# A change to a kernel

A Trainium2 kernel in raw Bass. Each change is traced through the code before it is run; then its result is given, and at the end why.

## The inputs

From the reference program:

~~~python
D_MODEL = 2048
BATCH = 1
SEQ = 512
DEPTH = 1
HEAD_DIM = 64
RWKV_WIDTH = 3 * D_MODEL // 8
POOL_WIDTH = D_MODEL // 4
SB_WIDTH = D_MODEL - RWKV_WIDTH - POOL_WIDTH
D_MIX = RWKV_WIDTH + POOL_WIDTH + SB_WIDTH
RWKV_HEADS = RWKV_WIDTH // HEAD_DIM
SB_HEADS = SB_WIDTH // HEAD_DIM
DECAY_RANK = 64
ICLR_RANK = 64
POOL_WINDOWS = (2, 4, 8, 16)
POOL_GROUPS = len(POOL_WINDOWS)
POOL_GROUP_WIDTH = POOL_WIDTH // POOL_GROUPS
SB_BLOCK = 128
RMS_EPS = 1e-6
GN_EPS = 64e-5
A_COLS = 4 * RWKV_WIDTH + DECAY_RANK + ICLR_RANK
B_COLS = 2 * POOL_WIDTH
C_COLS = 4 * SB_WIDTH
IN_COLS = A_COLS + B_COLS + C_COLS
_first_inputs = first_inputs
_narrow_inputs = first_inputs
DEPTH_2 = 2
CHUNK = 64
N_LEFT_CHUNKS = 8
BAND = (N_LEFT_CHUNKS + 1) * CHUNK
A_HEADS = 16
A_HEAD_DIM = 64
A_WIDTH = A_HEADS * A_HEAD_DIM
MAX_REL = 128
N_REL = 2 * MAX_REL + 1
S5_WIDTH = D_MODEL // 2
S5_GROUP = 16
S5_GROUPS = S5_WIDTH // S5_GROUP
S5_STATE = 64
DT_MIN = 0.001
DT_MAX = 0.1
EPS = 1e-6
def setup_inputs(seed=0):
    out = dict(first_inputs(seed))
    for name, value in second_inputs(seed + 1).items():
        if name != "x":
            out[name + "_2"] = value
    return out
def setup_inputs(seed=0):
    import zlib
    import numpy as np
    out = dict(_drawn_inputs(seed))
    spreads = {}
    factors = {'k_k': 7.946,
     'norm_even_g_2': 8.0,
     'w_in_even_2': 8.0,
     'rel_bias_2': 8.0,
     's5_lambda_re_2': 64.0,
     's5_lambda_im_2': 64.0,
     's5_log_dt_2': 64.0,
     's5_b_re_2': 64.0,
     's5_b_im_2': 64.0,
     's5_c_re_2': 64.0,
     's5_c_im_2': 64.0,
     's5_d_2': 8.0,
     'w_glu_2': 8.0,
     'b_glu_2': 30.462,
     'w_out_even_2': 8.0,
     'norm_odd_g_2': 8.0,
     'w_in_odd_2': 8.0,
     'b_forget_2': 8.0,
     'w_out_odd_2': 8.0}
    for name, (base, spread) in spreads.items():
        noise = np.random.default_rng([zlib.crc32(name.encode()), seed]).standard_normal(out[name].shape)
        drawn = base * np.exp(spread * noise) if base else spread * noise
        out[name] = __import__('jax').numpy.asarray(drawn.astype(out[name].dtype))
    for name, factor in factors.items():
        out[name] = (out[name] * factor).astype(out[name].dtype)
    return out
~~~

## The kernel

This version passes the check below. Parts that the changes do not touch are left out, as marked.

~~~python
from contextlib import ExitStack
import numpy as np
import concourse.bass as bass
from concourse import mybir
F32 = mybir.dt.float32
F32R = mybir.dt.float32r
I32 = mybir.dt.int32
ACT = mybir.ActivationFunctionType
ALU = mybir.AluOpType
AX = mybir.AxisListType
P = 128
T = 512
TB = T // P
D = 2048
KT = D // P
HK = KT // 2
RW_PAIRS, POOL_GROUPS, SB_PAIRS, EV_PAIRS, ODD_HEADS = 6, 4, 6, 8, 16
N_WDAD = 0
# ... lines 19 to 30 left out
N_TILES = N_OUT3 + KT
# ... lines 32 to 34 left out
PRM_G = 0
# ... lines 36 to 45 left out
PRM_BGLU = PRM_SD + 8
PRM_BF = PRM_BGLU + 8
PRM_COLS = PRM_BF + 1
# ... lines 49 to 85 left out
def slots(arena, first, count=1):
    return arena[:, first * T:(first + count) * T]
class Order:
    def __init__(self, eng, sem, base=0):
        self.eng, self.sem, self.base, self.turn, self.per, self.k = eng, sem, base, 0, 0, 0
    def loop(self, turn, per):
        self.turn, self.per, self.k = turn, per, 0
    def check(self):
        assert self.k == self.per, f"{self.k} increments, not {self.per}"
    def done(self, ins):
        ins.then_inc(self.sem, 1)
        self.k += 1
        return self.turn * self.per + (self.base + self.k)
    def then(self, ins):
        self.eng.wait_ge(self.sem, self.done(ins))
class Steps:
    def __init__(self, sem, names):
        self.sem, self.names = sem, names.split()
# ... lines 104 to 114 left out
    def wait_before(self, eng, unit):
        if not (isinstance(unit, int) and unit == 0):
            eng.wait_ge(self.sem, unit * len(self.names))
def build_program(nc, stream, x, params, consts, rel_bias, lora, pool_w, s5_b, s5_c, out):
    with ExitStack() as ctx:
        def sb(name, shape, dt=F32):
            return ctx.enter_context(nc.sbuf_tensor(name, shape, dt))
        def sem(name):
            return ctx.enter_context(nc.semaphore(name))
        act_hi = sb("act_hi", [P, KT, T], F32R)
        act_lo = sb("act_lo", [P, KT, T], F32R)
        mix = sb("mix", [P, KT * T])
        raw = sb("raw", [P, 2, HK, P])
        w_hi = sb("w_hi", [P, 4, HK, P], F32R)
        w_lo = sb("w_lo", [P, 4, HK, P], F32R)
        arena = sb("arena", [P, 30 * T])
        ident = sb("ident", [P, P])
        head_ones = sb("head_ones", [P, P])
        ones = sb("ones", [P, P])
        prm = sb("prm", [P, PRM_COLS])
# ... lines 135 to 142 stand in the diff
        evac_act = sem("evac_act")
# ... lines 144 to 152 stand in the diff
        norm_acc = sem("norm_acc")
        norm_mm = sem("norm_mm")
        norm_root = sem("norm_root")
        norm_rstd = sem("norm_rstd")
        norm_t = sem("norm_t")
        norm_hi = sem("norm_hi")
        norm_lo = sem("norm_lo")
        mix_hi = sem("mix_hi")
        mix_lo = sem("mix_lo")
        met = sem("met")
# ... lines 163 to 189 left out
        out_stored = sem("out_stored")
        block = ctx.enter_context(nc.Block())
        def meet(eng, k):
            eng.drain().then_inc(met, 1)
# ... lines 194 to 209 stand in the diff
        def gemm(pe, n, par, free=None, act_ready=None, halves=(0, 1), outputs=1):
            for h in halves:
                if h == 0 or outputs == 2:
                    if free is not None:
# ... lines 214 to 217 left out
                for j in range(HK):
                    kt = j if outputs == 2 else HK * h + j
                    if act_ready is not None and (outputs == 1 or h == 0):
                        pe.wait_ge(act_ready[0], act_ready[1] + kt + 1)
                    dst = ps[:, bank, :]
                    first = kt == 0
                    last = kt == (HK - 1 if outputs == 2 else KT - 1)
                    pe.matmul(dst, w_hi[:, slot, j, :], act_hi[:, kt, :], start=first, stop=False)
                    pe.matmul(dst, w_lo[:, slot, j, :], act_hi[:, kt, :], start=False, stop=False)
# ... lines 227 to 233 stand in the diff
                pe.wait_ge(ready, count + kt + 1)
                for tile in (n, n + 1):
                    dst, slot = ps[:, tile % 2, :], 2 * (tile % 2) + h
                    a = pe.matmul(dst, w_hi[:, slot, j, :], act_hi[:, kt, :], start=kt == 0, stop=False)
                    pe.matmul(dst, w_lo[:, slot, j, :], act_hi[:, kt, :], start=False, stop=False)
                    b = pe.matmul(dst, w_hi[:, slot, j, :], act_lo[:, kt, :], start=False, stop=kt == KT - 1)
                    if tile == n and j == HK - 1:
                        b.then_inc(pe_half, 1)
# ... lines 242 to 247 stand in the diff
        norm_in = [slots(arena, 16 + j) for j in range(4)]
        res_in = [slots(arena, 22), slots(arena, 23)]
# ... lines 250 to 265 stand in the diff
            gemm_two(pe, n0, mix_lo, KT * layer)
            with pe.Fori(1, KT // 2) as two:
                ft = two * 2
                for j in range(2):
                    gemm(pe, ft + (n0 + j), (n0 + j) % 2, free=(evac_dve, ft + (KT * layer + j - 1)))
            norm_tensor(pe, layer + 1)
        def out_vector(dve, layer, n0):
            def pair(ft):
                for j in range(2):
                    dve.wait_ge(res_loaded[j], ft * 8 + (16 * 8 * layer + 16))
                    dve.wait_ge(pe_half, ft * 2 + (2 * (n0 + j) + 2))
                    nc.vector.tensor_tensor(mix_tile(ft + j), ps[:, (n0 + j) % 2, :], res_in[j],
                                            ALU.add).then_inc(evac_dve, 1)
                    if j or not isinstance(ft, int):
                        accumulate(dve, layer + 1, ft + (j - 1), 1 - j)
            pair(0)
            with dve.Fori(1, KT // 2) as two:
                pair(two * 2)
            accumulate(dve, layer + 1, KT - 1, 1)
        def res_load(act, ft, j):
            return act.dma_start(res_in[j], residual[bass.ds(ft, 1), :, :].rearrange("a p t -> (a p) t"))
        def res_store(act, ft):
# ... lines 288 to 298 stand in the diff
                if more:
                    cast(act, ft * 2 + 2 * (n0 + j + 2), (2 * (n0 + j)) % 4)
                act.wait_ge(evac_dve, ft + (KT * layer + j + 1))
                square(act, layer + 1, ft + j, j)
                if not last_layer:
                    res_store(act, ft + j).then_inc(res_stored, 16)
                if more:
                    cast(act, ft * 2 + (2 * (n0 + j + 2) + 1), (2 * (n0 + j) + 1) % 4)
# ... lines 307 to 309 left out
            with act.Fori(1, KT // 2 - 1) as two:
                ft = two * 2
                for j in range(2):
                    tile(ft, j)
                    res_load(act, ft + 2 + j, j).then_inc(res_loaded[j], 16)
# ... lines 315 to 321 stand in the diff
                nc.scalar.activation(act_hi[:, bass.ds(ft, 1), :].rearrange("p a t -> p (a t)"),
                                     mix_tile(ft), ACT.Copy).then_inc(mix_hi, 1)
        def mix_split_vector(dve, layer):
            with dve.Fori(0, KT) as ft:
                dve.wait_ge(mix_hi, ft + (KT * layer + 1))
                nc.vector.tensor_tensor(act_lo[:, bass.ds(ft, 1), :].rearrange("p a t -> p (a t)"),
                                        mix_tile(ft),
# ... lines 329 to 335 stand in the diff
                return
# ... lines 337 to 349 stand in the diff
                        if norm == 3:
                            dve.wait_ge(out_turned, ft + (j - 3))
                        else:
                            dve.wait_ge(norm_lo, ft + (KT * norm + j - 3))
                    nc.vector.scalar_tensor_tensor(
                        out=norm_in[j], in0=mix_tile(ft + j), scalar=prm[:, bass.ds(ft + (PRM_G + KT * norm + j), 1)],
                        in1=rstd, op0=ALU.mult, op1=ALU.mult).then_inc(norm_t, 1)
            four_tiles(0)
            with dve.Fori(1, KT // 4) as four:
                four_tiles(four * 4)
        def norm_gpsimd(pool, norm):
            for ft in range(KT):
                pool.wait_ge(norm_hi, KT * norm + ft + 1)
# ... lines 363 to 409 stand in the diff
        pl_sum = [slots(arena, 4), slots(arena, 5)]
        pl_in = slots(arena, 6)
        pl_out = slots(arena, 7)
# ... lines 413 to 422 left out
        def pool_scalar(act):
# ... lines 424 to 426 left out
            for g in range(POOL_GROUPS):
# ... lines 428 to 430 left out
                taken(act, n, n % 2, lambda: nc.scalar.activation(pl_raw, ps[:, n % 2, :], ACT.Copy))
# ... lines 432 to 435 left out
        def pool_vector(dve):
            order = Order(dve, pl_dve)
            dve.wait_ge(pl_const, 32)
            for g in range(POOL_GROUPS):
# ... lines 440 to 454 left out
                nc.vector.tensor_tensor(pl_in, mean, pl_raw, ALU.subtract).then_inc(pl_d, 1)
# ... lines 456 to 531 left out
        def sb_scalar(act):
# ... lines 533 to 540 left out
            def unit(u, more):
# ... lines 542 to 544 left out
                nc.scalar.activation(sb_rt[0], ps[:, 6, :], ACT.Sqrt, bias=eps[:, 0:1],
                                     scale=1.0).then_inc(sb_root, 1)
                act.wait_ge(sb_sum, u * 2 + 2)
                nc.scalar.activation(sb_rt[1], ps[:, 7, :], ACT.Sqrt, bias=eps[:, 1:2],
                                     scale=1.0 / 64).then_inc(sb_root, 1)
# ... lines 550 to 555 left out
                nc.scalar.activation(sb_vt, ps[:, 7, :], ACT.Copy).then_inc(sb_vn, 1)
                for hd in range(2):
# ... lines 558 to 570 left out
                    nc.scalar.activation(sb_l_, sb_l_, ACT.Ln, bias=eps[:, 3:4]).then_inc(sb_l, 1)
# ... lines 572 to 579 left out
            def squares(u):
# ... lines 581 to 583 left out
                nc.scalar.activation(sq_q, sb_q, ACT.Square).then_inc(sb_sq, 1)
                nc.scalar.activation(sq_k, sb_k, ACT.Square).then_inc(sb_sq, 1)
# ... lines 586 to 593 left out
        def sb_vector(dve):
            dve.wait_ge(sb_const, 16)
            order = Order(dve, sb_dve)
            def unit(u):
# ... lines 598 to 627 left out
                nc.vector.tensor_tensor(mix_tile(u + 10), ps[:, 5, :], sb_gate, ALU.mult).then_inc(sb_mix, 1)
# ... lines 629 to 654 left out
        def spare(i, count=1):
# ... lines 656 to 683 left out
        def over_blocks(view, width, count=BH):
# ... lines 685 to 692 left out
        def rwkv_tensor(pe):
            A, V, S = rw_act, rw_dve, rw_pe
            def unit(u, more):
# ... lines 696 to 698 left out
                def fill(count):
# ... lines 700 to 702 left out
                    for step in steps:
                        j, kt = step // KT, step % KT
# ... lines 705 to 734 left out
                def turn(bank, name, block):
                    for g in range(NB):
                        mm = pe.transpose(ps[:, bank, g * P:(g + 1) * P], block(g), ident[:])
                    S.mark(mm, name)
# ... lines 739 to 866 left out
        def rwkv_scalar(act):
# ... lines 868 to 871 left out
            def load_up(u):
                act.dma_start(rw_up[:], lora[bass.ds(u, 1), :, :].rearrange("a p c -> (a p) c")).then_inc(
# ... lines 874 to 881 left out
            def unit(u, more):
# ... lines 883 to 888 left out
                def evac(j):
                    if more:
                        par = (N_RWKV + j) % 2
                        act.wait_ge(pe_half, (n + j) * 2 + 2)
                        nc.scalar.activation(rw_raw[j], ps[:, par, :], ACT.Copy).then_inc(evac_act, 1)
# ... lines 894 to 905 left out
                A.mark(nc.scalar.activation(rw_pprev, rw_pprev, ACT.Exp, scale=-DECAY), "pprev")
                S.wait(act, "kksum", u)
                A.mark(nc.scalar.activation(rw_sq, ps[:, 4, :], ACT.Sqrt), "kkroot")
                cast_next(0, 0)
                S.wait(act, "t_v", u)
                A.mark(nc.scalar.activation(rw_vn, blocks(ps[:, 6, :]), ACT.Copy), "n_v")
# ... lines 912 to 915 left out
                A.mark(nc.scalar.activation(rw_kdn, blocks(ps[:, 7, :]), ACT.Copy), "n_kd")
                S.wait(act, "t_kq", u)
                A.mark(nc.scalar.activation(
                    rw_km[:, :, :, 0, :], ps[:, 2, :].rearrange("p (g e c) -> p e g c", g=NB, e=2),
                    ACT.Copy), "n_kq")
                S.wait(act, "t_b", u)
                A.mark(nc.scalar.activation(rw_bn, blocks(ps[:, 3, :]), ACT.Copy), "n_b")
                for lv in range(1, LEVELS):
                    S.wait(act, f"u{lv}", u)
                    if lv == 5:
                        S.wait(act, "mv", u)
                        A.mark(nc.scalar.activation(
                            rw_km[:, :, :, 1, :], ps[:, 5, :].rearrange("p (e g c) -> p e g c", g=NB, e=2),
                            ACT.Copy), "mv")
                    A.mark(nc.scalar.activation(rw_u, heads_blocks(ps[:, 2, :]), ACT.Copy), f"u{lv}")
                    if lv == 1:
                        cast_next(1, 0)
                for e in range(2):
                    S.wait(act, f"gh{e}", u)
                    A.mark(nc.scalar.activation(rw_gh[e], blocks(ps[:, 6 + e, :]), ACT.Copy), f"gh{e}")
# ... lines 936 to 939 left out
                A.mark(nc.scalar.activation(by_parity(rw_y), parity_banks(6), ACT.Copy), "yown")
# ... lines 941 to 944 left out
                A.mark(nc.scalar.activation(rw_ysq, rw_yc, ACT.Square), "ysq")
                S.wait(act, "var", u)
                A.mark(nc.scalar.activation(rw_vr, ps[:, 7, :], ACT.Sqrt, bias=eps[:, 2:3],
                                            scale=1.0 / 64), "vroot")
# ... lines 949 to 952 left out
                A.wait(act, "gs", u)
                evac(3)
                cast_next(3, 1)
# ... lines 956 to 961 stand in the diff
            unit(RW_PAIRS - 1, False)
        def rwkv_vector(dve):
            A, V, S = rw_act, rw_dve, rw_pe
# ... lines 965 to 967 left out
            def shifted(dst, src, mu, tmp, then):
                then(tt(tmp[:, 1:T], src[:, 0:T - 1], src[:, 1:T], ALU.subtract), 0)
                then(ts(tmp[:, 0:1], src[:, 0:1], -1.0, None, ALU.mult), 1)
                then(stt(out=dst, in0=tmp, scalar=mu, in1=src, op0=ALU.mult, op1=ALU.add), 2)
            dve.wait_ge(evac_act, 1)
            shifted(rw_tw, slots(arena, 29), prm[:, PRM_MU_WDAD:PRM_MU_WDAD + 1], slots(arena, 9),
                    lambda ins, _: order.then(ins))
            tt(rw_fold[:], ident[:, 0:CHUNK], ident[:, CHUNK:P], ALU.add).then_inc(rw_folded, 1)
# ... lines 976 to 985 left out
            def unit(u, more=True):
# ... lines 987 to 993 left out
                then(tt(rw_pprev, rw_cs, rw_sg, ALU.subtract), "csp")
                A.wait(dve, "a", u)
                then(ts(rw_tmp, rw_a, 1.0, rw_col(u, RW_KA), ALU.subtract, ALU.mult), "t")
# ... lines 997 to 1007 left out
                then(nc.vector.reciprocal(rw_sq, rw_sq), "kkrec")
# ... lines 1009 to 1073 left out
                then(nc.vector.reciprocal(rw_vr, rw_vr), "vrec")
                then(stt(out=rw_yc, in0=rw_yc, scalar=rw_col(u, RW_GNG), in1=rw_vr, op0=ALU.mult,
                         op1=ALU.mult), "yn")
                then(stt(out=rw_yc, in0=rw_yc, scalar=rw_col(u, RW_GNB), in1=rw_bon, op0=ALU.add,
                         op1=ALU.add), "ynb")
                A.wait(dve, "gs", u)
                then(tt(mix_tile(u), rw_yc, rw_gate, ALU.mult), "mix")
# ... lines 1081 to 1086 stand in the diff
            unit(RW_PAIRS - 1, more=False)
        at_q_in, at_k_in, at_v_in, at_gate = (slots(arena, j) for j in range(4))
        at_q, at_k, at_v = (slots(arena, 4 + j) for j in range(3))
        at_p = slots(arena, 7, 4).rearrange("p (b k) -> p b k", b=TB)
# ... lines 1091 to 1094 left out
        at_st = sb("at_st", [P, 3, TB])
# ... lines 1096 to 1104 left out
        class Attention:
            def __init__(self, name, layer, n0, units, heads, shift, tile0, scale):
                self.layer, self.n0, self.units, self.heads, self.shift = layer, n0, units, heads, shift
                self.tile0, self.scale = tile0, scale
                hs = range(heads)
                self.pe = Steps(sem(name + "_pe"), "vt " + " ".join(f"s{h} tp{h} pv{h}" for h in hs))
                self.act = Steps(sem(name + "_act"), "vn " + " ".join(
                    " ".join(f"e{h}_{b}" for b in range(TB)) + f" pt{h}" for h in hs))
                self.dve = Steps(sem(name + "_dve"), "qc kc nc " + " ".join(
                    f"diag{h} " + " ".join(f"mx{h}_{b}" for b in range(TB)) + f" rec{h} "
                    + " ".join(f"sc{h}_{b}" for b in range(TB)) for h in hs) + " mix")
        odd = Attention("od", 2, N_ODD, ODD_HEADS, 1, 28, 0, float(P) ** -0.5)
        def attention_tensor(pe, at):
            A, V, S = at.act, at.dve, at.pe
            width = P // at.heads
            def unit(u, more):
# ... lines 1121 to 1127 left out
                for b in range(TB):
                    mm = pe.transpose(ps[:, 7, b * P:(b + 1) * P], at_v_in[:, b * P:(b + 1) * P], ident[:])
                S.mark(mm, "vt")
                for h in range(at.heads):
                    rows = slice(width * h, width * h + width)
# ... lines 1133 to 1169 left out
        def attention_scalar(act, at):
            A, V, S = at.act, at.dve, at.pe
            def take(u, j):
                par = (at.n0 + j) % 2
                src = ps[:, par, :]
# ... lines 1175 to 1181 left out
            def unit(u, more):
                A.start(u)
                def fill(j):
                    if more:
                        if j < 2:
                            V.wait(act, "qc" if j == 0 else "kc", u)
                        if j == 3:
                            V.wait(act, "mix", u)
# ... lines 1190 to 1193 left out
                for h in range(at.heads):
                    if h:
                        S.wait(act, f"tp{h - 1}", u)
                    for b in range(TB):
                        V.wait(act, f"mx{h}_{b}", u)
                        A.mark(nc.scalar.activation(
                            at_p[:, b, 0:(b + 1) * P], ps[:, 2 + b, 0:(b + 1) * P], ACT.Exp,
                            bias=at_st[:, 0, b:b + 1], accum_out=at_st[:, 1, b:b + 1]), f"e{h}_{b}")
# ... lines 1202 to 1246 left out
                V.mark(tt(mix_tile(u + at.tile0), ps[:, 6, :], at_gate, ALU.mult), "mix")
# ... lines 1248 to 1272 left out
        def even_tensor(pe):
# ... lines 1274 to 1317 left out
            def turn(u):
                pe.wait_ge(evac_act, u * 2 + (N_EVEN + 1 - EV_LAST))
                for b in range(TB):
                    mm = pe.transpose(ps[:, 7, b * P:(b + 1) * P], ev_v_in[:, b * P:(b + 1) * P], ident[:])
                mm.then_inc(ev_turned, 1)
# ... lines 1323 to 1331 left out
        def even_scalar(act):
# ... lines 1333 to 1341 left out
            def unit(u, j, more):
# ... lines 1343 to 1349 left out
                for h in range(2):
                    for b in EV_ORDER:
                        V.wait(act, f"mx{h}_{b or 2}", u)
                        c, o, w = ev_block(h, b), ev_place(h, b), (b + 1) * P
                        A.mark(nc.scalar.activation(ev_p[:, o:o + w], psf[:, c:c + w], ACT.Exp,
                                                    bias=ev_st[:, h, 0, b:b + 1],
                                                    accum_out=ev_st[:, h, 1, b:b + 1]), f"e{h}_{b}")
# ... lines 1357 to 1362 left out
                if more:
                    V.wait(act, "mix", u)
# ... lines 1365 to 1378 left out
        def even_vector(dve):
            A, V, S = ev_act, ev_dve, ev_pe
            tt, ts = nc.vector.tensor_tensor, nc.vector.tensor_scalar
            def unit(u):
                V.start(u)
                for h in range(2):
                    S.wait(dve, f"s{h}", u)
                    bias = at_bias[:, bass.ds(u * 2 + h, 1), :]
# ... lines 1387 to 1406 left out
                V.mark(tt(mix_tile(u), ps[:, 2, :], ev_gate, ALU.mult), "mix")
# ... lines 1408 to 1415 left out
        def bias_scalar(act):
# ... lines 1417 to 1420 left out
            act.dma_start(at_bias, bass.AP(bias_rows.tensor, 0, [[1, P], [384, 16], [1, 256]])).then_inc(
# ... lines 1422 to 1431 left out
        def bias_vector(dve):
# ... lines 1433 to 1436 left out
            nc.vector.tensor_scalar(rows[:, 127:383], rel[:, 256:0:-1], rel[:, 256:257], None,
                                    ALU.subtract).then_inc(bias_ready, 1)
# ... lines 1439 to 1449 left out
        def forget_scalar(act):
# ... lines 1451 to 1454 left out
            nc.scalar.activation(fg_t[0], ps[0:16, par, :], ACT.Identity,
                                 bias=prm[0:16, PRM_BF:PRM_BF + 1]).then_inc(evac_act, 1)
# ... lines 1457 to 1460 left out
            nc.scalar.activation(fg_t[2], fg_t[2], ACT.Ln, bias=eps[0:16, 3:4]).then_inc(fg.sem, 1)
        def forget_vector(dve):
# ... lines 1463 to 1468 left out
            nc.vector.scalar_tensor_tensor(out=fg_t[2], in0=fg_t[1], scalar=2.0, in1=fg_t[0], op0=ALU.mult,
                                           op1=ALU.subtract).then_inc(fg.sem, 1)
            fg.wait(dve, "l", 0)
            nc.vector.tensor_tensor(fg_t[1], fg_t[1], fg_t[2], ALU.subtract).then_inc(fg.sem, 1)
# ... lines 1473 to 1581 left out
        def s5_scalar(act):
# ... lines 1583 to 1594 left out
            nc.scalar.activation(s5_are, s5_w1, ACT.Sin, bias=eps[:, 4:5], scale=-1.0).then_inc(s5_pre_act, 1)
            act.wait_ge(s5_pre_act, 3)
            nc.scalar.activation(s5_w2, s5_w1, ACT.Copy).then_inc(s5_pre_act, 1)
            for e in range(2):
                act.wait_ge(s5_pre_pe, e + 1)
                nc.scalar.activation(s5_bt[e], psf[:, (2 + 2 * e) * T:(4 + 2 * e) * T],
                                     ACT.Copy).then_inc(s5_pre_act, 1)
# ... lines 1602 to 1604 left out
            def matrices(dst, slot, i, name):
                both = slots(arena, slot, 4).rearrange("p (e w) -> p e w", e=2)
                src = both[:, :, bass.ds(i * P, P)] if not isinstance(i, int) else both[:, :, i * P:(i + 1) * P]
                A.mark(nc.scalar.activation(dst.rearrange("p (e w) -> p e w", e=2), src, ACT.Copy), name)
            def parts(i, k):
                c = i * 4 + k
                for dst, src in ((s5_upper[k], s5_fh), (s5_lower[k], s5_fl)):
                    col = src[:, c:c + 1] if isinstance(i, int) else src[:, bass.ds(c, 1)]
                    nc.scalar.activation(dst, s5_time, ACT.Copy, scale=col).then_inc(s5_parts, 1)
            def tables(i, k, later, more=True):
# ... lines 1615 to 1626 left out
                A.mark(nc.scalar.activation(s5_cos[k % 2], s5_abs, ACT.Sin, bias=eps[:, 4:5],
                                            scale=-UNDER_2PI), f"cos{k}")
# ... lines 1629 to 1632 left out
            def gelu(i):
                nc.scalar.activation(mix_tile(i + 8), mix_tile(i + 8), ACT.Gelu_apprx_tanh).then_inc(s5_gelu, 1)
            def spill(i, j, par):
# ... lines 1636 to 1643 left out
                else:
                    taken(act, n, bank, lambda: nc.scalar.activation(place, ps[:, bank, :], ACT.Copy,
                                                                     scale=0.125 if j == 1 else 1.0))
# ... lines 1647 to 1713 left out
        def s5_vector(dve):
# ... lines 1715 to 1779 left out
            for e in range(2):
                big = s5_ct[e].rearrange("p (q g c) -> p q g c", g=2, c=16)
                src = chans(slots(arena, 27 + e))
# ... lines 1783 to 1835 left out
            with dve.Fori(1, S5_TILES) as i:
# ... lines 1837 to 1851 left out
        def glu_scalar(act):
            act.dma_start(slots(arena, 0, 8).rearrange("p (j t) -> p j t", j=8),
                          gates.rearrange("j p t -> p j t")).then_inc(gate_loaded, 16)
            for j in range(8):
                nc.scalar.activation(act_hi[:, j, :], mix_tile(8 + j), ACT.Copy).then_inc(glu_hi, 1)
            for o in range(8):
                n, h = N_GLU + o // 2, o % 2
                if h == 0:
                    cast(act, n * 2 + 4, (2 * n) % 4)
# ... lines 1861 to 1863 left out
                nc.scalar.activation(glu_sg[h], ps[:, h, :], ACT.Sigmoid,
                                     bias=prm[:, PRM_BGLU + o:PRM_BGLU + o + 1]).then_inc(evac_act, 1)
                if h == 1:
                    cast(act, n * 2 + 5, (2 * n + 1) % 4)
        def glu_vector(dve):
            dve.wait_ge(gate_loaded, 16)
            for j in range(8):
                dve.wait_ge(glu_hi, j + 1)
                nc.vector.tensor_tensor(act_lo[:, j, :], mix_tile(8 + j), act_hi[:, j, :].bitcast(F32),
                                        ALU.subtract).then_inc(glu_lo, 1)
            for o in range(8):
                dve.wait_ge(evac_act, GLU_TAKEN + o + 1)
                nc.vector.tensor_tensor(glu_sg[o % 2], glu_sg[o % 2], mix_tile(8 + o),
                                        ALU.mult).then_inc(glu_sgm, 1)
                dve.wait_ge(glu_sgm, o + 1)
                nc.vector.tensor_tensor(mix_tile(8 + o), glu_sg[o % 2], glu_gate[o],
                                        ALU.mult).then_inc(glu_mul, 1)
        glu_sgm = sem("glu_sgm")
# ... lines 1882 to 1888 stand in the diff
                    mm = pe.transpose(ps[:, 2 + ft % 2, b * P:(b + 1) * P],
                                      norm_in[ft % 4][:, b * P:(b + 1) * P], ident[:])
                mm.then_inc(out_turned, 1)
        def result_scalar(act):
            for ft in range(KT):
                act.wait_ge(out_turned, ft + 1)
                nc.scalar.activation(out_nat[:, :, ft * P:(ft + 1) * P], blocks(ps[:, 2 + ft % 2, :]),
                                     ACT.Copy).then_inc(out_copied, 1)
                if ft % 4 == 3:
                    cols = slice((ft - 3) * P, (ft + 1) * P)
                    act.wait_ge(out_copied, ft + 1)
                    act.dma_start(out[:, cols].rearrange("(b p) d -> p b d", p=P),
                                  out_nat[:, :, cols]).then_inc(out_stored, 16)
            act.wait_ge(out_stored, 16 * 4)
        @block.gpsimd
        def _(pool):
            for c, v in enumerate((64 * RMS_EPS, RMS_EPS, GN_EPS, 1.0, np.pi / 2)):
                last = nc.gpsimd.memset(eps[:, c:c + 1], float(v))
# ... lines 1907 to 1913 stand in the diff
                    rest(m, m % 4)
                with pool.Fori(-(-m0 // 4), m1 // 4) as i:
                    for s in range(4):
                        rest(i * 4 + s, s)
                for m in range(m1 // 4 * 4, m1):
# ... lines 1919 to 1925 stand in the diff
            s5_gpsimd(pool, rest)
            rests(2 * N_EVEN, 2 * (N_F + 2))
            norm_gpsimd(pool, 2)
            rests(2 * (N_F + 2), 2 * N_TILES)
# ... lines 1930 to 1936 stand in the diff
            meet(pe, 2)
            sb_tensor(pe)
            meet(pe, 3)
            out_tensor(pe, 0, N_OUT1, N_OUT1)
# ... lines 1941 to 1953 left out
            out_tensor(pe, 2, N_OUT3, N_OUT3 - odd.shift)
            meet(pe, 10)
            result_tensor(pe)
# ... lines 1957 to 1964 stand in the diff
            meet(act, 2)
            sb_scalar(act)
            meet(act, 3)
            mix_split_scalar(act, 0)
            out_scalar(act, 0, N_OUT1)
            norm_scalar(act, 1)
# ... lines 1971 to 1980 left out
            norm_scalar(act, 2)
# ... lines 1982 to 1987 left out
            norm_scalar(act, 3)
            meet(act, 10)
            result_scalar(act)
        @block.vector
# ... lines 1992 to 1998 stand in the diff
            meet(dve, 2)
            sb_vector(dve)
            meet(dve, 3)
            mix_split_vector(dve, 0)
            out_vector(dve, 0, N_OUT1)
            norm_vector(dve, 1)
# ... lines 2005 to 2014 left out
            norm_vector(dve, 2)
# ... lines 2016 to 2022 left out
            norm_vector(dve, 3)
def weight_tile(w, cols):
    k = w.shape[0] // P
    t = w[:, cols:cols + P].reshape(k, P, P).transpose(1, 0, 2)
# ... lines 2027 to 2081 left out
~~~

## The check

Each version is built for the chip and then run in the instruction-level simulator with its race detector on. The run must end, and the outputs must be finite and agree with the reference within bounds. A version can fail by a data race, a semaphore race, a deadlock, NaN or inf, wrong values, a read of memory that it has not written, or a refusal by the build. The simulator fills memory that was never written with NaN and refuses most reads of bytes that still belong to an earlier tile.

## Change 1, to the kernel above

~~~diff
--- before.py
+++ after.py
@@ -135,8 +135,10 @@
         eps = sb("eps", [P, 8])
         ps = ctx.enter_context(nc.psum_tensor("ps", [P, 8, T], F32))
         psf = ps[:, :, :].rearrange("p b t -> p (b t)")
+        first_raw = arena[:, 24 * T:28 * T].rearrange("p (h k c) -> p h k c", h=2, k=HK)
         residual = nc.dram_tensor("residual", (KT, P, T), F32, kind="Internal").ap()
         raw_loaded = [sem("raw_loaded0"), sem("raw_loaded1")]
+        first_loaded = [sem("first_loaded0"), sem("first_loaded1")]
         cast_done = sem("cast_done")
         split_done = sem("split_done")
         pe_half = sem("pe_half")
@@ -144,9 +146,13 @@
         evac_dve = sem("evac_dve")
         consts_loaded = sem("consts_loaded")
         eps_set = sem("eps_set")
-        x_loaded = sem("x_loaded")
+        x_loaded = [sem(f"x_loaded{b}") for b in range(TB)]
+        x_sq = sem("x_sq")
+        x_root = sem("x_root")
+        x_rstd = sem("x_rstd")
+        x_scaled = sem("x_scaled")
         x_turned = sem("x_turned")
-        x_tile = sem("x_tile")
+        x_back = sem("x_back")
         res_stored = sem("res_stored")
         res_loaded = [sem("res_loaded0"), sem("res_loaded1")]
         norm_sq = sem("norm_sq")
@@ -194,16 +200,19 @@
             eng.wait_ge(met, 3 * k)
         @block.sync
         def _(sp):
+            def load(tile, h):
+                return sp.dma_start(raw[:, h, :, :].rearrange("p k c -> p (k c)"),
+                                    stream[bass.ds(tile, 1), h, :, :].rearrange("a p w -> (a p) w"))
+            for h in range(2):
+                load(0, h).then_inc(raw_loaded[h], 16)
             sp.dma_start(ident[:], consts[:, C_IDENT:C_IDENT + P]).then_inc(consts_loaded, 16)
             sp.dma_start(head_ones[:], consts[:, C_HEAD:C_HEAD + P]).then_inc(consts_loaded, 16)
             sp.dma_start(ones[:], consts[:, C_ONES:C_ONES + P]).then_inc(consts_loaded, 16)
             sp.dma_start(prm[:], params).then_inc(consts_loaded, 16)
-            def load(tile, h):
-                return sp.dma_start(raw[:, h, :, :].rearrange("p k c -> p (k c)"),
-                                    stream[bass.ds(tile, 1), h, :, :].rearrange("a p w -> (a p) w"))
-            load(0, 0).then_inc(raw_loaded[0], 16)
-            load(0, 1).then_inc(raw_loaded[1], 16)
-            with sp.Fori(1, N_TILES) as n:
+            for h in range(2):
+                sp.dma_start(first_raw[:, h, :, :].rearrange("p k c -> p (k c)"),
+                             stream[1, h, :, :]).then_inc(first_loaded[h], 16)
+            with sp.Fori(2, N_TILES) as n:
                 for h in range(2):
                     sp.wait_ge(split_done, n * 2 + h - 1)
                     load(n, h).then_inc(raw_loaded[h], 16)
@@ -227,7 +236,7 @@
                     mm = pe.matmul(dst, w_hi[:, slot, j, :], act_lo[:, kt, :], start=False,
                                    stop=last)
                 mm.then_inc(pe_half, 1)
-        def gemm_two(pe, n, ready, count):
+        def gemm_two(pe, n, ready, count, between=None):
             pe.wait_ge(split_done, n * 2 + 4)
             for kt in range(KT):
                 h, j = kt // HK, kt % HK
@@ -242,6 +251,8 @@
                     if tile > n and kt == KT - 1:
                         a.then_inc(pe_half, 1)
                         b.then_inc(pe_half, 1)
+                if between is not None:
+                    between(kt)
         sq = [slots(arena, 24), slots(arena, 25)]
         sq_sum = slots(arena, 21)
         root, rstd = slots(arena, 26), slots(arena, 27)
@@ -250,16 +261,16 @@
         def mix_tile(ft):
             return mix[:, bass.ds(ft * T, T)] if not isinstance(ft, int) else mix[:, ft * T:(ft + 1) * T]
         def norm_tensor(pe, norm):
-            pe.wait_ge(norm_acc, KT * (norm + 1))
+            pe.wait_ge(norm_acc, KT * norm)
             pe.matmul(ps[:, 7, :], ones[:], sq_sum, start=True, stop=True).then_inc(norm_mm, 1)
         def accumulate(dve, norm, ft, j):
-            dve.wait_ge(norm_sq, ft + (KT * norm + 1))
+            dve.wait_ge(norm_sq, ft + (KT * (norm - 1) + 1))
             if isinstance(ft, int) and ft == 0:
-                if norm:
-                    dve.wait_ge(norm_mm, norm)
+                if norm > 1:
+                    dve.wait_ge(norm_mm, norm - 1)
                 nc.vector.tensor_copy(sq_sum, sq[j]).then_inc(norm_acc, 1)
             else:
-                dve.wait_ge(norm_acc, ft + KT * norm)
+                dve.wait_ge(norm_acc, ft + KT * (norm - 1))
                 nc.vector.tensor_tensor(sq_sum, sq_sum, sq[j], ALU.add).then_inc(norm_acc, 1)
         def out_tensor(pe, layer, n0, before):
             pe.wait_ge(evac_act, before)
@@ -288,11 +299,11 @@
             return act.dma_start(residual[bass.ds(ft, 1), :, :].rearrange("a p t -> (a p) t"), mix_tile(ft))
         def square(act, norm, ft, j):
             if not (isinstance(ft, int) and ft < 2):
-                act.wait_ge(norm_acc, ft + (KT * norm - 1))
+                act.wait_ge(norm_acc, ft + (KT * (norm - 1) - 1))
             nc.scalar.activation(sq[j], mix_tile(ft), ACT.Square).then_inc(norm_sq, 1)
         def out_scalar(act, layer, n0):
             last_layer = layer == 2
-            act.wait_ge(res_stored, 16 * KT * (layer + 1))
+            act.wait_ge(res_stored, 16 * (TB + KT * layer))
             for j in range(2):
                 res_load(act, j, j).then_inc(res_loaded[j], 16)
             def tile(ft, j, more=True):
@@ -315,7 +326,7 @@
             for j in range(2):
                 tile(KT - 2, j, more=not last_layer)
             if not last_layer:
-                act.wait_ge(res_stored, 16 * KT * (layer + 2))
+                act.wait_ge(res_stored, 16 * (TB + KT * (layer + 1)))
         def mix_split_scalar(act, layer):
             act.wait_ge(pe_half, 2 * (N_OUT1, N_OUT2, N_OUT3)[layer])
             with act.Fori(0, KT) as ft:
@@ -329,7 +340,7 @@
                                         act_hi[:, bass.ds(ft, 1), :].rearrange("p a t -> p (a t)").bitcast(F32),
                                         ALU.subtract).then_inc(mix_lo, 1)
         def norm_scalar(act, norm):
-            act.wait_ge(norm_mm, norm + 1)
+            act.wait_ge(norm_mm, norm)
             nc.scalar.activation(root, ps[:, 7, :], ACT.Sqrt, bias=eps[:, 1:2],
                                  scale=1.0 / D).then_inc(norm_root, 1)
             if norm == 3:
@@ -337,13 +348,13 @@
             with act.Fori(0, KT // 4) as four:
                 ft = four * 4
                 for j in range(4):
-                    act.wait_ge(norm_t, ft + (KT * norm + j + 1))
+                    act.wait_ge(norm_t, ft + (KT * (norm - 1) + j + 1))
                     nc.scalar.activation(act_hi[:, bass.ds(ft + j, 1), :].rearrange("p a t -> p (a t)"),
                                          norm_in[j], ACT.Copy).then_inc(norm_hi, 1)
         def norm_vector(dve, norm):
-            dve.wait_ge(norm_root, norm + 1)
+            dve.wait_ge(norm_root, norm)
             nc.vector.reciprocal(rstd, root).then_inc(norm_rstd, 1)
-            dve.wait_ge(norm_rstd, norm + 1)
+            dve.wait_ge(norm_rstd, norm)
             def four_tiles(ft):
                 for j in range(4):
                     if not (isinstance(ft, int) and ft == 0):
@@ -363,47 +374,83 @@
                 nc.gpsimd.tensor_tensor(act_lo[:, ft, :], norm_in[ft % 4], act_hi[:, ft, :].bitcast(F32),
                                         ALU.subtract).then_inc(norm_lo, 1)
         def cast(act, m, s):
-            act.wait_ge(raw_loaded[s % 2], (m - s) * 8 + (16 * (s // 2) + 16))
+            if isinstance(m, int) and m < 4:
+                act.wait_ge((raw_loaded, first_loaded)[m // 2][s % 2], 16)
+            else:
+                act.wait_ge(raw_loaded[s % 2], (m - s) * 8 + 16 * (s // 2))
             if not (isinstance(m, int) and m < 4):
                 act.wait_ge(pe_half, m - 3)
-            nc.scalar.activation(w_hi[:, s, :, :], raw[:, s % 2, :, :], ACT.Copy).then_inc(cast_done, 1)
+            src = first_raw if isinstance(m, int) and m in (2, 3) else raw
+            nc.scalar.activation(w_hi[:, s, :, :], src[:, s % 2, :, :], ACT.Copy).then_inc(cast_done, 1)
         def taken(act, n, par, body):
             cast(act, n * 2 + 4, (2 * par) % 4)
             act.wait_ge(pe_half, n * 2 + 2)
             body().then_inc(evac_act, 1)
             cast(act, n * 2 + 5, (2 * par + 1) % 4)
-        x_in = slots(arena, 0, 16).rearrange("p (b d) -> p b d", b=TB)
+        x_in = mix[:, :].rearrange("p (b d) -> p b d", b=TB)
+        x_n = slots(arena, 0, 16).rearrange("p (b d) -> p b d", b=TB)
+        x_t = [slots(arena, 10 + ft) for ft in range(KT)]
+        x_st = sb("x_st", [P, 3, TB])
+        def gain(norm, ft):
+            return prm[:, PRM_G + KT * norm + ft:PRM_G + KT * norm + ft + 1]
         def load_tensor(pe):
             pe.wait_ge(consts_loaded, 64)
-            pe.wait_ge(x_loaded, 64)
+            def turn(ft, src):
+                for b in range(TB):
+                    mm = pe.transpose(ps[:, 2 + ft % 4, b * P:(b + 1) * P], src[:, b, ft * P:(ft + 1) * P], ident[:])
+                mm.then_inc(x_turned, 1)
+            def scaled(ft):
+                if ft % 4 == 0:
+                    pe.wait_ge(x_scaled, 4 * (TB - 1) + ft // 4 + 1)
+                if ft >= 4:
+                    pe.wait_ge(norm_lo, ft - 3)
+                turn(ft, x_n)
+            for ft in range(4):
+                scaled(ft)
+            gemm_two(pe, N_WDAD, norm_lo, 0, between=lambda kt: scaled(kt + 4) if kt + 4 < KT else None)
             for ft in range(KT):
-                if ft >= 2:
-                    pe.wait_ge(x_tile, ft - 1)
-                for b in range(TB):
-                    mm = pe.transpose(ps[:, 2 + ft % 2, b * P:(b + 1) * P],
-                                      x_in[:, b, ft * P:(ft + 1) * P], ident[:])
-                mm.then_inc(x_turned, 1)
-            norm_tensor(pe, 0)
+                if ft >= 4:
+                    pe.wait_ge(x_back, ft - 3)
+                turn(ft, x_in)
         def load_vector(dve):
+            for b in range(TB):
+                dve.wait_ge(x_root, b + 1)
+                nc.vector.reciprocal(x_st[:, 2, b:b + 1], x_st[:, 1, b:b + 1]).then_inc(x_rstd, 1)
+                dve.wait_ge(x_rstd, b + 1)
+                for c in range(4):
+                    cols = slice(c * T, (c + 1) * T)
+                    nc.vector.tensor_scalar(x_n[:, b, cols], x_in[:, b, cols], x_st[:, 2, b:b + 1], None,
+                                            ALU.mult).then_inc(x_scaled, 1)
             for ft in range(KT):
-                dve.wait_ge(x_turned, ft + 1)
-                nc.vector.tensor_copy(mix_tile(ft), ps[:, 2 + ft % 2, :]).then_inc(x_tile, 1)
-                if ft:
-                    accumulate(dve, 0, ft - 1, (ft - 1) % 2)
-            accumulate(dve, 0, KT - 1, 1)
+                dve.wait_ge(norm_hi, ft + 1)
+                nc.vector.scalar_tensor_tensor(
+                    out=act_lo[:, ft, :], in0=ps[:, 2 + ft % 4, :], scalar=gain(0, ft),
+                    in1=act_hi[:, ft, :].bitcast(F32), op0=ALU.mult, op1=ALU.subtract).then_inc(norm_lo, 1)
+            for ft in range(KT):
+                dve.wait_ge(x_turned, KT + ft + 1)
+                nc.vector.tensor_copy(x_t[ft], ps[:, 2 + ft % 4, :]).then_inc(x_back, 1)
         def load_scalar(act):
             for b in range(TB):
-                act.dma_start(x_in[:, b, :], x[b * P:(b + 1) * P, :]).then_inc(x_loaded, 16)
+                act.dma_start(x_in[:, b, :], x[b * P:(b + 1) * P, :]).then_inc(x_loaded[b], 16)
             act.wait_ge(eps_set, 1)
-            for m in range(4):
-                cast(act, m, m)
+            for b in range(TB):
+                cast(act, b, b)
+                act.wait_ge(x_loaded[b], 16)
+                nc.scalar.activation(slots(arena, 16, 4), x_in[:, b, :], ACT.Square,
+                                     accum_out=x_st[:, 0, b:b + 1]).then_inc(x_sq, 1)
+                act.wait_ge(x_sq, b + 1)
+                nc.scalar.activation(x_st[:, 1, b:b + 1], x_st[:, 0, b:b + 1], ACT.Sqrt, bias=eps[:, 1:2],
+                                     scale=1.0 / D).then_inc(x_root, 1)
+            act.wait_ge(consts_loaded, 64)
             for ft in range(KT):
-                act.wait_ge(x_tile, ft + 1)
-                if ft >= 2:
-                    act.wait_ge(norm_acc, ft - 1)
-                nc.scalar.activation(sq[ft % 2], mix_tile(ft), ACT.Square).then_inc(norm_sq, 1)
-                res_store(act, ft).then_inc(res_stored, 16)
-            act.wait_ge(res_stored, 16 * KT)
+                act.wait_ge(x_turned, ft + 1)
+                nc.scalar.activation(act_hi[:, ft, :], ps[:, 2 + ft % 4, :], ACT.Copy,
+                                     scale=gain(0, ft)).then_inc(norm_hi, 1)
+        def load_store(act):
+            for q in range(4):
+                act.wait_ge(x_back, 4 * q + 4)
+                act.dma_start(residual[4 * q:4 * q + 4, :, :].rearrange("a p t -> p a t"),
+                              slots(arena, 10 + 4 * q, 4).rearrange("p (a t) -> p a t", a=4)).then_inc(res_stored, 16)
         pl_raw, pl_gate = slots(arena, 0), slots(arena, 1)
         pl_w = slots(arena, 2).rearrange("p (g d) -> p g d", g=POOL_GROUPS)
         pl_inv = slots(arena, 3)[:, 0:POOL_GROUPS * 16].rearrange("p (g t) -> p g t", g=POOL_GROUPS)
@@ -956,6 +1003,7 @@
                 A.finish()
             for j in range(4):
                 take(0, j)
+            act.wait_ge(res_stored, 16 * TB)
             unit(0, True)
             with act.Fori(1, RW_PAIRS - 1) as u:
                 unit(u, True)
@@ -1081,6 +1129,7 @@
                 V.finish()
             shift(0, 0)
             shift(0, 1)
+            dve.wait_ge(res_stored, 16 * TB)
             unit(0)
             with dve.Fori(1, RW_PAIRS - 1) as u:
                 unit(u)
@@ -1882,7 +1931,7 @@
         out_nat = slots(arena, 0, 16).rearrange("p (b d) -> p b d", b=TB)
         def result_tensor(pe):
             for ft in range(KT):
-                pe.wait_ge(norm_t, 3 * KT + ft + 1)
+                pe.wait_ge(norm_t, 2 * KT + ft + 1)
                 if ft >= 2:
                     pe.wait_ge(out_copied, ft - 1)
                 for b in range(TB):
@@ -1907,7 +1956,8 @@
             last.then_inc(eps_set, 1)
             def rest(m, s):
                 pool.wait_ge(cast_done, m + 1)
-                nc.gpsimd.tensor_tensor(w_lo[:, s, :, :], raw[:, s % 2, :, :],
+                src = first_raw if isinstance(m, int) and m in (2, 3) else raw
+                nc.gpsimd.tensor_tensor(w_lo[:, s, :, :], src[:, s % 2, :, :],
                                         w_hi[:, s, :, :].bitcast(F32), ALU.subtract).then_inc(split_done, 1)
             def rests(m0, m1):
                 for m in range(m0, min(m1, -(-m0 // 4) * 4)):
@@ -1919,7 +1969,6 @@
                     rest(m, m % 4)
             for m in range(4):
                 rest(m, m)
-            norm_gpsimd(pool, 0)
             rests(4, 2 * (N_U + 2))
             norm_gpsimd(pool, 1)
             rests(2 * (N_U + 2), 2 * (N_ZB + 2))
@@ -1930,7 +1979,6 @@
         @block.tensor
         def _(pe):
             load_tensor(pe)
-            gemm_two(pe, N_WDAD, norm_lo, 0)
             rwkv_tensor(pe)
             meet(pe, 1)
             pool_tensor(pe)
@@ -1957,8 +2005,8 @@
         @block.scalar
         def _(act):
             load_scalar(act)
-            norm_scalar(act, 0)
             taken(act, N_WDAD, 0, lambda: nc.scalar.activation(slots(arena, 29), ps[:, 0, :], ACT.Copy))
+            load_store(act)
             rwkv_scalar(act)
             meet(act, 1)
             pool_scalar(act)
@@ -1992,7 +2040,6 @@
         def _(dve):
             dve.wait_ge(consts_loaded, 64)
             load_vector(dve)
-            norm_vector(dve, 0)
             rwkv_vector(dve)
             meet(dve, 1)
             pool_vector(dve)
~~~

### Trace

1. Hunks in order.
- Names: `first_raw` (arena slots 24 to 27), `first_loaded`, per-block `x_loaded`, and `x_sq`, `x_root`, `x_rstd`, `x_scaled`, `x_back`; `x_tile` goes.
- sync: tile 0 loads first, tile 1 goes to `first_raw`, the loop starts at 2.
- `gemm_two` gains `between`.
- `norm_tensor`, `accumulate`, `square`, `norm_scalar`, `norm_vector`, `result_tensor`: counts drop by one norm.
- `out_scalar`: `res_stored` is rebased to `16 * (TB + ...)`.
- `cast` and `rest`: sources and counts.
- The load phase is rewritten: `x_in` in mix, `x_n` in slots 0 to 15, `x_t` in slots 10 to 25, `x_st`, PSUM banks 2 to 5; `load_store` is new.
- rwkv: two `res_stored` waits. Streams: norm 0 calls removed.

2. Weight loads. Does `raw_loaded` still count right with tile 1 gone? Tile 0 gives 16, tile 2 gives 32, tile n gives 16n. `cast` waits `(m - s) * 8 + 16 * (s // 2)`: m=4, s=0 gives 32 (tile 2); m=7, s=3 gives 32+16=48 (tile 3); m=10, s=2 gives 64+16=80 (tile 5). All equal 16(m//2). For m<4, `(raw_loaded, first_loaded)[m // 2][s % 2]` at 16 picks tile 0 or tile 1. `rest` picks the same source by the same test, and its Fori values are not ints.

3. Is raw overwritten early? The n=2 load waits split_done 3 (h=0) and 4 (h=1); raw's last readers were m=0 and m=1, finished at split_done 2. n=3 waits 5 and 6, which are m=4 and m=5. One load per semaphore is in flight, since each split follows its cast, and that cast waited for the previous load. The Trainium skill's DMA page warns about two DMAs sharing one semaphore; that case does not arise here.

4. Statistics. ACT runs `cast(b, b)`, waits `x_loaded[b]`, then squares 2048 elements into slots 16 to 19 with `accum_out=x_st[:, 0, b:b+1]`. The next write of slots 16 to 19 comes after `act.wait_ge(x_sq, b + 1)`, so the dump is ordered. Sqrt uses eps column 1 = RMS_EPS and scale 1/D, after `eps_set`. DVE waits x_root, takes the reciprocal and waits x_rstd before the scalar operand is read. All three rows of `x_st` are written before use, and it adds 48 bytes of data per partition.

5. Scaling and transposes. DVE writes `x_n` in order b, c with 16 increments. PE waits `4 * (TB - 1) + ft // 4 + 1`: ft=0 gives 13, the chunk (b=3, c=0); ft=15 gives 16. Every b of that chunk is done, because VectorE is a strict FIFO and each increment rides on its instruction. ident comes under `consts_loaded` 64; ACT waits 64 too before reading `gain`.

6. PSUM banks, first pass. Tile ft uses bank 2 + ft%4. ACT reads it, increments norm_hi, and DVE reads it only after norm_hi ft+1, so ACT and DVE never meet in one bank. PE refills at ft>=4 after norm_lo ft-3: ft=4 waits 1, which is tile 0; ft=15 waits 12, which is tile 11, the previous user. The open accumulation groups are in banks 0 and 1; the transposes' flag clearing stays in their own banks.

7. Can `between` deadlock? PE issues scaled 0 to 3, then gemm_two waits split_done 4. Casts 0 to 3 need only loads and come early on ACT; Pool does the four rests at once. At kt=0 it waits norm_lo 1, then scaled(4) waits the same 1. At kt=11 it waits 12, then scaled(15) waits 12. kt=15 waits 16, which needs tile 15, transposed at kt=11. ACT's cast 4 comes after load_scalar and nothing in this phase needs it. No cycle.

8. Is the arithmetic sound? act_hi = round(ps*gain); act_lo = ps*gain - act_hi, with one PSUM tensor input and one SBUF, as the Trainium skill's PSUM page allows. An AP scale on Copy is an ACTIVATE per-partition operand. The gain index PRM_G + ft matches norm 0. Values match the old norm.

9. Second pass: transposes of `x_in`. Tiles 0 to 3 have no explicit wait; banks 2 to 5 last held tiles 12 to 15, and PE passed norm_lo 16 at kt=15. For ft>=4, x_back ft-3 frees the bank. DVE waits x_turned 16+ft+1, 17 to 32, then writes `x_t`.

10. Arena overlaps. `x_t[0..5]` covers `x_n` slots 10 to 15: x_turned 17 follows all sixteen x_n turns in PE order. `x_t[6..9]` covers the Square dump: DVE waited x_root 4, after x_sq 4. `x_t[14..15]` covers first_raw slots 24 and 25: casts and rests 2 and 3 ended by split_done 4, which PE awaited before gemm_two. In rwkv DVE writes `mix_tile(u)` after x_turned 32.

11. Stores. `load_store` waits x_back 4q+4 and sends slots 10+4q; four increments give 64 = 16*TB. out_scalar layer 0 waits 64, then ends at 16*20; layer 1 starts at 16*20. This agrees. Does rwkv overwrite slots 10 to 25 while the stores read? Before the new waits, DVE writes rw_tw through slot 9 and runs shift(0, 0) and shift(0, 1); ACT runs four takes into rw_raw. Slot 9 is outside `x_t` and its x_n readers have finished. The slots of rw_raw, rw_tw and the shifts are left out, so that part stays open. `unit(0)` on both engines sits behind `res_stored` 64.

12. rwkv's PSUM use: banks 2 to 5 are last read by DVE before x_back 16. ACT passes load_store only after x_back 16, and DVE's rwkv steps follow on its own queue. PE's first rwkv waits are left out; any step from these parts carries the order.

13. Rebased norms. Norm 1: `accumulate` waits norm_sq ft+1 and norm_acc ft; ft=0 skips norm_mm; `norm_tensor` waits 16; norm_scalar, norm_vector wait 1. Norm 2: 32 and 2. result_tensor waits norm_t 2*16+ft+1, since norms 1 and 2 gave 32. norm_hi and norm_lo still receive 16 in the load phase, so Pool's `KT * norm + ft + 1` and the DVE wait on `KT * norm + j - 3` stand unchanged. With `norm_gpsimd(pool, 0)` gone, Pool goes from rest 3 to rest 4, waiting cast_done 5, which ACT supplies in `taken`.

14. Weighing: every printed count and overlap closes. The riskiest access is the residual store's read of slots 10 to 25 beside early rwkv writes, closed for the bulk by `dve.wait_ge(res_stored, 16 * TB)` and its ACT twin; the few writes before them rest on unseen slots, where a race would be the likeliest fault. The forecast is a pass.

Verdict before the run: it passes the check (chance of passing: 82 in 100).

### Result

The version passed the check. It also gave the right result on a Trainium2 chip.

## Why change 1 passed

A near version failed with a semaphore race:

~~~text
SemaphoreRace: SP (I-58) increments semaphore 100:raw_loaded0 from 16 to 32 and is not ordered after Activation (I-10629)'s wait for it >= 16, which can be met by SP (I-52) (incremented it to 16) and also by this update: on hardware the wait may pass after either.
~~~

From that version to this one:

~~~diff
--- before.py
+++ after.py
@@ -139,4 +139,5 @@
         residual = nc.dram_tensor("residual", (KT, P, T), F32, kind="Internal").ap()
         raw_loaded = [sem("raw_loaded0"), sem("raw_loaded1")]
+        first_loaded = [sem("first_loaded0"), sem("first_loaded1")]
         cast_done = sem("cast_done")
         split_done = sem("split_done")
@@ -211,5 +212,5 @@
             for h in range(2):
                 sp.dma_start(first_raw[:, h, :, :].rearrange("p k c -> p (k c)"),
-                             stream[1, h, :, :]).then_inc(raw_loaded[h], 16)
+                             stream[1, h, :, :]).then_inc(first_loaded[h], 16)
             with sp.Fori(2, N_TILES) as n:
                 for h in range(2):
@@ -374,5 +375,8 @@
                                         ALU.subtract).then_inc(norm_lo, 1)
         def cast(act, m, s):
-            act.wait_ge(raw_loaded[s % 2], (m - s) * 8 + (16 * (s // 2) + 16))
+            if isinstance(m, int) and m < 4:
+                act.wait_ge((raw_loaded, first_loaded)[m // 2][s % 2], 16)
+            else:
+                act.wait_ge(raw_loaded[s % 2], (m - s) * 8 + 16 * (s // 2))
             if not (isinstance(m, int) and m < 4):
                 act.wait_ge(pe_half, m - 3)
~~~

The start now has two weight tiles in flight before anything waits. sync issues tile 0 into `raw` and tile 1 into `first_raw` with only the four constant loads and no wait between them, so the easiest break is the meaning of "16" in `cast`.

In the near version both loads did `.then_inc(raw_loaded[h], 16)`. The message names the semaphore and both increments: I-52 and I-58 on SP raise `raw_loaded0`, and Activation I-10629 waits for 16. Likely I-52 is tile 0's half 0, I-58 is tile 1's, and the wait is the one in `cast(0, 0)`. The rule is in the message, and the Trainium skill's DMA page gives the same one: two DMAs in flight on one semaphore can fill each other's count.

The passing version sends tile 1 to `first_loaded[h]` and waits on `(raw_loaded, first_loaded)[m // 2][s % 2]`. The next increment of `raw_loaded[h]` is tile 2's load. It stands behind `sp.wait_ge(split_done, n * 2 + h - 1)`, 3 for half 0 and 4 for half 1, so cast 0 or cast 1 has already passed its wait.

The count `(m - s) * 8 + 16 * (s // 2)` drops one 16 to match: m=4 waits 32. The near version on a chip: not run.

The trace in hindsight. The forecast was right. Steps 2 and 3 decided it: tile 1 has its own semaphore, the counts equal 16(m//2), and "One load per semaphore is in flight". Recounted: m=4 gives 32, m=7 gives 48, m=10 gives 80; the n=2 loads wait for 3 and 4.

Step 3 cites the shared-semaphore hazard that the near version fell into.

Steps 11 and 12 rested on left-out lines: the slots of `rw_raw`, `rw_tw` and `shift`, and PE's first waits in rwkv. The pass settles the doubt about early rwkv writes against the residual store for the checker, and the chip run gave the right result.

To carry over. When a prefetch puts a second DMA in flight before the first has been waited for, check that the two do not increment one semaphore on which a wait counts only the first, and recount every later wait when one is moved to its own semaphore.
